# A change to a kernel

A Trainium2 kernel in raw Bass. Each change is traced through the code before it is run; then its result is given, and at the end why.

## The inputs

From the reference program:

~~~python
D_MODEL = 1024
BATCH = 1
SEQ = 128
DEPTH = 2
DEC_BATCH = 1
DEC_SEQ = 256
PAST_LEN = 128
GRID_W = 64
Q_BLOCK = 128
RET_CHUNK = 128
ROPE_BASE = 10000.0
EPS = 1e-6
MLA_HEADS = 8
MLA_NOPE = 64
MLA_ROPE = 32
MLA_V = 64
MLA_Q_LORA = 384
MLA_KV_LORA = 256
GQA_HEADS = 8
GQA_KV_HEADS = 2
GQA_HD = 64
RET_HEADS = 4
RET_DK = 64
RET_DV = 128
DIFF_HEADS = 4
DIFF_D = 64
DIFF_DV = 128
N_BRANCH = 4
BRANCH_W = 512
N_EXPERTS = 32
TOP_K = 4
N_GROUPS = 4
TOPK_GROUPS = 2
EXPERT_FF = 256
SHARED_FF = 256
ROUTE_SCALE = 2.5
IN_COLS = (MLA_Q_LORA + MLA_KV_LORA + MLA_ROPE
           + (GQA_HEADS + 2 * GQA_KV_HEADS) * GQA_HD
           + RET_HEADS * (2 * RET_DK + 2 * RET_DV)
           + DIFF_HEADS * (4 * DIFF_D + DIFF_DV)
           + N_BRANCH * D_MODEL)
kernel_name = "hybrid_diffusion_prefix_trunk_step"
~~~

The reference program's inputs, by name, type and shape:

~~~text
x_prompt: float32 [1, 128, 1024]
x_sample: float32 [1, 256, 1024]
cache_mla_ckv: float32 [1, 2, 128, 256]
cache_mla_kpe: float32 [1, 2, 128, 32]
cache_gqa_k: float32 [1, 2, 128, 2, 64]
cache_gqa_v: float32 [1, 2, 128, 2, 64]
cache_diff_k: float32 [1, 2, 128, 4, 2, 64]
cache_diff_v: float32 [1, 2, 128, 4, 128]
state_ret: float32 [1, 2, 2, 4, 64, 128]
c: float32 [1, 1024]
c_ctx: float32 [1024]
w_mod: float32 [2, 1024, 6144]
b_mod: float32 [2, 6144]
g_pre1: float32 [2, 1024]
g_post1: float32 [2, 1024]
g_pre2: float32 [2, 1024]
g_post2: float32 [2, 1024]
w_in: float32 [2, 1024, 8608]
g_mla_q: float32 [2, 384]
w_mla_uq: float32 [2, 384, 768]
g_mla_kv: float32 [2, 256]
w_mla_ukv: float32 [2, 256, 1024]
g_gqa_q: float32 [2, 64]
g_gqa_k: float32 [2, 64]
ret_decay: float32 [2, 2, 4]
g_ret: float32 [2, 512]
diff_lambda: float32 [2, 4, 64]
g_diff: float32 [2, 128]
w_br: float32 [2, 4, 512, 1024]
w_out: float32 [2, 1024, 1024]
w_router: float32 [2, 1024, 32]
b_router: float32 [2, 32]
w_exp_gu: float32 [2, 32, 1024, 512]
w_exp_down: float32 [2, 32, 256, 1024]
w_sh_gu: float32 [2, 1024, 512]
w_sh_down: float32 [2, 256, 1024]
~~~

## The kernel

This version passes the check below. Parts that the changes do not touch are left out, as marked.

~~~python
import math
from contextlib import ExitStack
import numpy as np
import concourse.bass as bass
from concourse import mybir
P = 128
D = 1024
KD = D // P
T = 3
DEPTH = 2
F32 = mybir.dt.float32
U32 = mybir.dt.uint32
# ... lines 13 to 16 left out
EPS = 1e-6
C = 512
Q_LORA, KV_LORA, M_ROPE, M_NOPE, M_V, M_HEADS = 384, 256, 32, 64, 64, 8
M_HD = M_NOPE + M_ROPE
HALF = M_HEADS // 2
HD, G_HEADS, G_KV = 64, 8, 2
R_HEADS, R_DK, R_DV = 4, 64, 128
F_HEADS, F_DV = 4, 128
NE, TOPK, NG, TOPG, FF = 32, 4, 4, 2, 256
EG = NE // NG
ROUTE_SCALE = 2.5
NBR = 4
BW = 512
SEG = {}
# ... lines 31 to 36 left out
ZC = _at
SEGS = list(SEG)
Z_CQ, Z_CKV, Z_KPE = 0, Q_LORA, Q_LORA + KV_LORA
Z_GQ, Z_GK = SEG["gq"][0], SEG["gkv"][0]
Z_GV = Z_GK + G_KV * HD
Z_RQ = SEG["rqk"][0]
Z_RK = Z_RQ + R_HEADS * R_DK
# ... lines 44 to 46 left out
Z_MERGED = Z_DK
Z_M = Z_RV
GAIN = {}
_at = 0
for _name, _n in (("q", Q_LORA), ("kv", KV_LORA), ("gq", HD), ("gk", HD), ("ret", R_HEADS * R_DV), ("diff", F_DV)):
    GAIN[_name] = slice(_at, _at + _n)
# ... lines 53 to 59 stand in the diff
    k[:, K_ID:K_ID + P] = np.eye(P)
    j, i = np.meshgrid(np.arange(P), np.arange(P), indexing="ij")
# ... lines 62 to 76 left out
            k[:, at_c + t * d:at_c + (t + 1) * d] = cos[t * P:(t + 1) * P].reshape(P, d)
            k[:, at_s + t * d:at_s + (t + 1) * d] = sin[t * P:(t + 1) * P].reshape(P, d)
# ... lines 79 to 84 stand in the diff
        init = 0.8 - 0.6 * math.exp(-0.3 * layer)
        lam[layer] = [init, 1.0 - init]
# ... lines 87 to 89 left out
        self.number, self.taker, self.rank, self.banks, self.before = {}, {}, {}, {}, {}
        self.taken = {"act": 0, "dve": 0}
        self.last = {}
    def add(self, key, taker, bank=None):
        assert key not in self.number
        self.number[key] = len(self.number)
        self.taker[key] = taker
        self.taken[taker] += 1
        self.rank[key] = self.taken[taker]
        self.banks[key] = self.number[key] % 8 if bank is None else bank
        self.before[key] = self.last.get(self.banks[key])
        self.last[self.banks[key]] = key
    def filled(self, key):
        return self.number[key] + 1
    def bank(self, key):
        return self.banks[key]
# ... lines 106 to 110 left out
MAPS = attention_maps()
def plan_jobs():
    jobs = PsumJobs()
# ... lines 114 to 175 left out
    for n in range(NBR):
        for k in range(4):
            jobs.add(("oT", n, k), "dve")
# ... lines 179 to 187 stand in the diff
            jobs.add(("out", c, t), "act")
    for k in range(KD):
# ... lines 190 to 209 left out
NT = NE + MORE + 1
# ... lines 211 to 214 left out
SLOTS = 3
SLOT = KD * C
RAW, HIGHS = 4, 2
PIECE = 4 * C
SPLITS = [("z", s, h) for s in SEGS for h in range(2)]
Z_PIECES = len(SPLITS)
PIECES = SPLITS + [(w, c) for c in range(2) for w in ("uq", "ukv")]
_gates = [p for n in range(NBR) for c in range(2) for p in (("gl", n, c, 0), ("gl", n, c, 1), ("br", n, c, 0))]
_out = [("out", c, h) for c in range(2) for h in range(2)]
SPLITS, PIECES = SPLITS + _gates + _out, PIECES + _gates + _out
OUT_PIECES = len(SPLITS) - len(_out)
PIECE_AT = {key: i for i, key in enumerate(PIECES)}
# ... lines 227 to 229 left out
for _g in ("ma", "mb", "g", "d"):
    for _m in MAPS[_g]:
        for _key in ((("S1", *_m), ("S2", *_m)) if _g == "d" else (_m,)):
# ... lines 233 to 238 stand in the diff
        def sb(name, n, parts=P):
            return ctx.enter_context(nc.sbuf_tensor(name, [parts, n], F32))
        def sb_twice(name, n):
            at = -(-nc.sbuf_base // 32) * 32
            return sb(name, n), nc.alloc_sbuf_tensor_at(f"{name}_split", [P, n], F32R, offset=at)
        const = sb("const", K_N)
        x = sb("x", T * D)
        hT, hTr = sb_twice("hT", KD * T * P)
# ... lines 247 to 259 left out
        rrec = sb("rrec", 10)
        stat = sb("stat", 36)
        rs = sb("rs", 36)
        dec = sb("dec", 32)
        scratch, scratchr = sb_twice("scratch", 7 * HALF * M_HD + (G_HEADS + G_KV) * HD)
# ... lines 265 to 268 left out
        qT, qTr = sb_twice("qT", 2 * 4 * T * P)
        kT, kTr = sb_twice("kT", 2 * 4 * 4 * P)
# ... lines 271 to 281 left out
        kdup = sb("kdup", 4 * G_KV * 2 * HD)
        psum = ctx.enter_context(nc.psum_tensor("psum", [P, 8, C], F32))
        names = ["psum_filled", "act_emptied", "dve_emptied", "params_in", "bmod_in",
# ... lines 285 to 288 left out
                 "dec_ready", "qkfb_ready", "masks_raw", "mask_ready", "state_ready", "state_out", "ro_ready",
                 "do_ready", "gate_ready", "merged_ready", "m_squared", "x_ready", "chosen_ready", "slots_ready", "ones_ready", "gathers", "sp_steps", "table_reset", "slots_out", "table_in", "rows_out", "tables_ready", "summed", "silu_ready",
# ... lines 291 to 297 stand in the diff
        const_in = nc.alloc_semaphore("const_in")
# ... lines 299 to 304 left out
        xv = x[:, :].rearrange("p (t n) -> p t n", t=T)
        hTv = hT[:, :].rearrange("p (k n) -> p k n", k=KD)
# ... lines 307 to 322 left out
        qfb = vm[:, 0:T * R_HEADS * 2 * R_DK].rearrange("p (t h f d) -> p t h f d", t=T, h=R_HEADS, f=2)
        kfb = km[:, :].rearrange("p (t h f d) -> p t h f d", t=T, h=R_HEADS, f=2)
# ... lines 325 to 329 left out
        mask = kdup[:, 0:512].rearrange("p (h n) -> p h n", h=R_HEADS)
        AT = [r.rearrange("p (h n) -> p h n", h=R_HEADS) for r in (PTb[:, 0:512], Pb[:, 0:512], Pb[:, 512:1024])]
        maskb = kdup[:, 512:1024].rearrange("p (h n) -> p h n", h=R_HEADS)
        first_map = Pb[:, :].rearrange("p (s n) -> p s n", s=3)
        second_map = qm[:, 0:2 * T * P].rearrange("p (s n) -> p s n", s=2)
        def split_rows(high, low, k):
            return [v.rearrange("p (k n) -> p k n", k=k) for v in (high, low)]
# ... lines 337 to 343 stand in the diff
        zero_row = kT[:, 2560:2560 + D]
        gp = kT[:, 0:2 * D].rearrange("p (v n) -> p v n", v=2)
        gpost = kT[:, 2 * D:3 * D]
        merged = z[:, :, Z_MERGED:Z_MERGED + D]
        m_row = z[:, :, Z_M:Z_M + D]
        acc = zf[:, 0:3 * D].rearrange("p (t n) -> p t n", t=T)
        xn2 = zf[:, 3 * D:6 * D].rearrange("p (t n) -> p t n", t=T)
# ... lines 351 to 357 left out
        cmpj = zf[:, 7680:10752].rearrange("p (t n) -> p t n", t=T)
# ... lines 359 to 372 left out
        before = earlier.rearrange("p (i j) -> p i j", i=NE)
# ... lines 374 to 400 left out
        def filled(key):
            return S["psum_filled"], J.filled(key)
        def emptied(key):
            return S["act_emptied" if J.taker[key] == "act" else "dve_emptied"], J.rank[key]
        def bank(key, n=C, parts=slice(0, P)):
            return psum[parts, J.bank(key), 0:n]
# ... lines 407 to 434 left out
            def link(ins):
                n[0] += 1
                ins.then_inc(sem, 1)
                eng.wait_ge(sem, n[0])
# ... lines 439 to 490 left out
        with nc.Fori(0, DEPTH) as l:
            with nc.Block() as block:
# ... lines 493 to 562 left out
                def _(pool):
# ... lines 564 to 590 left out
                    for kt in range(4):
                        src = tile_rows(c_gk, Z_GK, G_KV * HD, kt).rearrange("p (k d) -> p k d", d=HD)
# ... lines 593 to 597 left out
                    for t in (1, 2):
                        for at in (Z_DQ, Z_DK):
                            ins = rope(nc.gpsimd, link, t, z[:, t, at:at + 512].rearrange("p (h d) -> p h d", d=HD), rtmp[:, :],
                                       2 * F_HEADS, HD, K_C64, K_S64)
# ... lines 602 to 607 stand in the diff
                        pool.dma_start(so, state_ctx[64 * r:64 * r + 64, :].rearrange("p (h v) -> p h v", h=R_HEADS)
                                       ).then_inc(S["cache_out"], 16)
                    def head_rows(at):
                        return z[:, :, at:at + 512].rearrange("p t (h d) -> p t h d", d=128)
# ... lines 612 to 622 left out
                    nc.gpsimd.memset(zero_row, 0.0).then_inc(S["zeros_ready"], 1)
                    pool.wait_ge(S["zeros_ready"], 1)
                    pool.dma_start(a["y_slots"].rearrange("(p i) n -> p i n", i=NT)[:, NE:, :],
                                   zero_row[:, None, :].to_broadcast([P, NT - NE, D])).then_inc(S["zeros_out"], 16)
                    def fetch_gates(n):
                        for v in range(2):
                            pool.dma_start(gp[:, v, :], spread(a["gate_rows"][n, v])).then_inc(S["gates_in"], 16)
                        pool.dma_start(gpost, spread(rows(a["g_post1" if n == 0 else "g_post2"], l))).then_inc(S["gates_in"], 16)
                    pool.wait_ge(*filled(("R", T - 1)))
                    nc.gpsimd.memset(ones, 1.0).then_inc(S["ones_ready"], 1)
                    pool.wait_ge(*filled(("mgT", 0)))
                    pool.wait_ge(S["zeros_out"], 16)
                    fetch_gates(0)
                    pool.wait_ge(*filled(("gu", "s", 0)))
                    fetch_gates(1)
                    pool.wait_ge(S["table_reset"], 16)
                    pool.wait_ge(S["slots_ready"], 1)
                    for i in range(T * TOPK):
                        pool.indirect_dma_start(a["slot_tokens"], bass.IndirectOffsetOnAxis(ap=slot_u[:, i:i + 1], axis=0),
                                                token_u[:, i // TOPK:i // TOPK + 1], None).then_inc(S["slots_out"], 16)
                    pool.wait_ge(S["slots_out"], 16 * T * TOPK)
# ... lines 644 to 646 left out
                    def gather(tile, e, n):
                        col = tokens[:, tile:tile + 1] if isinstance(tile, int) else tokens[:, bass.ds(tile, 1)]
                        nc.gpsimd.tensor_copy(index[:, e:e + 1], col).then_inc(S[f"index_copied{e}"], 1)
# ... lines 650 to 674 left out
                def _(act):
# ... lines 676 to 698 left out
                    def square_rows(v, junk_rows, sem):
                        for t in range(T):
                            nc.scalar.activation(junk_rows[:, t], v[:, t], ACT.Square,
                                                 accum_out=stat[:, t:t + 1]).then_inc(S[sem], 1)
                    def root(n, site):
                        act.wait_ge(S["var_ready"], site + 1)
                        nc.scalar.activation(rs[:, 0:n], stat[:, 0:n], ACT.Sqrt).then_inc(S["root_ready"], 1)
# ... lines 706 to 708 left out
                    def modulated(name, n):
                        for k in range(KD):
                            act.wait_ge(*filled((name, k)))
                            for v, cols in ((0, slice(0, P)), (1, slice(P, T * P))):
                                ins = nc.scalar.activation(hTv[:, k, cols], psum[:, J.bank((name, k)), cols], ACT.Identity,
                                                           scale=modTv[:, 2 * n + 1, k, v:v + 1], bias=modTv[:, 2 * n, k, v:v + 1])
                            ins.then_inc(S["act_emptied"], 1)
                    def decays():
                        act.wait_ge(S["absx_ready"], 1)
                        nc.scalar.activation(small[:, 8:16], small[:, 0:8], ACT.Exp, scale=-1.0).then_inc(S["expx_ready"], 1)
# ... lines 719 to 721 left out
                        for q in range(4):
                            f = q % 2
                            nc.scalar.activation(dec[:, 4 * q:4 * q + 4], small[:, 32 + 4 * f:36 + 4 * f], ACT.Exp,
                                                 scale=const[:, K_POS + q:K_POS + q + 1])
                        for f in range(2):
                            ins = nc.scalar.activation(dec[64 * f:64 * f + 64, 16:20], small[64 * f:64 * f + 64, 32 + 4 * f:36 + 4 * f],
                                                       ACT.Exp, scale=float(P))
                        ins.then_inc(S["dec_ready"], 1)
# ... lines 730 to 743 stand in the diff
                        act.wait_ge(*filled(("z", s, t)))
                        nc.scalar.activation(z[:, t, at:at + n], bank(("z", s, t), n),
                                             ACT.Silu if s == "rg" else ACT.Copy).then_inc(S["act_emptied"], 1)
                    for j in range(Z_PIECES):
                        _, s, half = SPLITS[j]
# ... lines 749 to 847 left out
                    for t in range(T):
                        act.wait_ge(*filled(("R", t)))
                        for h in range(R_HEADS):
                            ins = nc.scalar.activation(z[:, t, Z_RQ + h * R_DV:Z_RQ + (h + 1) * R_DV],
                                                       psum[:, J.bank(("R", t)), h * R_DV:(h + 1) * R_DV], ACT.Copy,
                                                       accum_out=mu[:, t * 4 + h:t * 4 + h + 1])
# ... lines 854 to 862 left out
                    def gate(n, c, t):
                        i = (n * 2 + c) * T + t
                        act.wait_ge(*filled(("gl", n, c, t)))
# ... lines 866 to 871 stand in the diff
                            for k in range(4):
                                act.wait_ge(*filled(("oT", n, k)))
                                nc.scalar.activation(oT_split[0][:, k], bank(("oT", n, k), 384), ACT.Copy).then_inc(S["oT_high"], 1)
# ... lines 875 to 904 stand in the diff
                        nc.scalar.activation(xn2[:, t, C:], bank(("hrow", t, 1)), ACT.Copy).then_inc(S["act_emptied"], 1)
                    act.wait_ge(*filled(("route",)))
                    nc.scalar.activation(rt[:, R_EXP], bank(("route",), T * NE).rearrange("p (t e) -> p t e", t=T), ACT.Exp,
                                         scale=-1.0).then_inc(S["act_emptied"], 1)
                    act.dma_start(a["slot_tokens"].rearrange("(p i) o -> p (i o)", i=NT), a["no_tokens"]).then_inc(S["table_reset"], 16)
                    for t in range(T):
                        act.wait_ge(*emptied(("hrow", t, 0)))
                        act.wait_ge(*emptied(("hrow", t, 1)))
                        act.dma_start(a["token_rows"][t * P:(t + 1) * P, :], xn2[:, t, :]).then_inc(S["rows_out"], 16)
# ... lines 914 to 928 left out
                    def steps(turn, last=False):
                        for e in range(2):
                            less = LESS["filled"][e] if last else 0
                            if not last:
                                act.wait_ge(*job_filled(turn, e, "xt0"))
                                nc.scalar.activation(xT[:, e, 0:4].rearrange("p k n -> p (k n)"), psum[:, BANK_XT, :],
                                                     ACT.Copy).then_inc(S["act_emptied"], 1)
# ... lines 936 to 939 left out
                            nc.scalar.activation(aT[:, e].rearrange("p f n -> p (f n)"), psum[:, BANK_AT, 0:FF],
                                                 ACT.Copy).then_inc(S["act_emptied"], 1)
                            act.wait_ge(*job_filled(turn, e, "y0", less))
                            act.wait_ge(S[f"y_written{e}"], turn * 16 + 16)
                            nc.scalar.activation(yrow[:, e, 0:C], psum[:, BANK_Y, :], ACT.Copy).then_inc(S["act_emptied"], 1)
# ... lines 945 to 953 stand in the diff
                    link = linker(dve, S["dve_link"])
                    def variance(at, n, count, site):
                        V.tensor_scalar(stat[:, at:at + n], stat[:, at:at + n], 1.0 / count, EPS, ALU.mult,
                                        ALU.add).then_inc(S["var_ready"], 1)
                        one_over_root(n, site)
                    def one_over_root(n, site):
                        dve.wait_ge(S["root_ready"], site + 1)
                        link(V.reciprocal(rs[:, 0:n], rs[:, 0:n]))
                    def empty(key, dst, src):
                        dve.wait_ge(*filled(key))
                        V.tensor_copy(dst, src).then_inc(S["dve_emptied"], 1)
                    dve.wait_ge(S["x_squared"], T)
# ... lines 966 to 979 left out
                    V.scalar_tensor_tensor(small[:, 32:40], rdec[:, :], 0.0, small[:, 40:48], ALU.min, ALU.subtract).then_inc(S["lg_ready"], 1)
# ... lines 981 to 984 left out
                    link(V.tensor_tensor(lamv[:, 4:5], lamv[:, 2:3], lamv[:, 3:4], ALU.subtract))
                    link(V.tensor_tensor(lamv[:, 4:5], lamv[:, 4:5], lamv[:, 6:7], ALU.add))
# ... lines 987 to 993 stand in the diff
                        cols = modrow[:, m * C:(m + 1) * C]
                        V.tensor_tensor(cols, cols, bank(("mod", m), C, slice(0, 2)), ALU.add).then_inc(S["dve_emptied"], 1)
                    empty(("modT",), modT[:, :], bank(("modT",), 4 * KD * 2))
                    dve.wait_ge(*emptied(("modT",)))
                    for n in range(2):
# ... lines 999 to 1012 stand in the diff
                    heads = G_HEADS + G_KV
# ... lines 1014 to 1030 left out
                    def roots_of_heads():
                        dve.wait_ge(S["root_ready"], 2)
                        V.reciprocal(rs[:, 0:36], rs[:, 0:36]).then_inc(S["head_rs"], 1)
                        dve.wait_ge(S["head_rs"], 1)
                    def norm_low_rank(c):
                        at, n, g, done = ((Z_CQ, Q_LORA, "q", "cq_ready"), (Z_CKV, KV_LORA, "kv", "ckv_ready"))[c]
                        for t in range(T):
# ... lines 1038 to 1046 stand in the diff
                        at_seg = SPLITS[j][1:]
                        if at_seg == ("rqk", 0):
# ... lines 1049 to 1064 left out
                    for kt in range(4):
                        src = c_kpe[:, :] if kt == 1 else z[:, (0, None, 1, 2)[kt], Z_KPE:Z_KPE + M_ROPE]
# ... lines 1067 to 1085 left out
                                V.tensor_scalar(out_cols(*key), bank(("O",) + key, HD), rrec[:, s:s + 1], None,
                                                ALU.mult).then_inc(S["dve_emptied"], 1)
# ... lines 1088 to 1099 left out
                            V.tensor_copy(vmv[:, kt, c * HALF:(c + 1) * HALF, :], both[:, :, M_NOPE:]).then_inc(S["dve_emptied"], 1)
# ... lines 1101 to 1110 left out
                            dve.wait_ge(S["cache_out"], 16 * 6)
                        softmax_maps(g)
# ... lines 1113 to 1130 stand in the diff
                    def difference(i):
                        n = P * len(keys_of(m[i][2]))
# ... lines 1133 to 1139 left out
                        V.scalar_tensor_tensor(p1, p2, rrec[:, q + 1:q + 2], p1, ALU.mult, ALU.add).then_inc(S["pd_ready"], 1)
                    for i in range(len(m) + 1):
                        if i < len(m):
                            largest(("S1",) + m[i])
                            largest(("S2",) + m[i])
                        if i >= 1:
# ... lines 1146 to 1151 stand in the diff
                    dve.wait_ge(*filled(("KV", 1)))
                    V.tensor_tensor(state2[0:64], state1[0:64], psum[0:64, J.bank(("KV", 1)), :].rearrange("p (h v) -> p h v", h=R_HEADS),
                                    ALU.add).then_inc(S["dve_emptied"], 1)
                    dve.wait_ge(*filled(("KV", 2)))
                    V.tensor_tensor(state1[64:128], state1[64:128], psum[64:128, J.bank(("KV", 2)), :].rearrange("p (h v) -> p h v", h=R_HEADS),
# ... lines 1157 to 1169 stand in the diff
                    V.tensor_scalar(stat[:, 0:24], stat[:, 0:24], 1.0 / R_DV, EPS, ALU.mult, ALU.add).then_inc(S["var_ready"], 1)
                    dve.wait_ge(S["root_ready"], 3)
                    V.reciprocal(rs[:, 0:24], rs[:, 0:24]).then_inc(S["branch_rs"], 1)
                    def merge(n, c, t):
                        i = GATES.index((n, c, t))
                        dst = merged[:, t, c * C:(c + 1) * C]
                        dve.wait_ge(*emptied(("gl", n, c, t)))
                        dve.wait_ge(*filled(("br", n, c, t)))
                        V.tensor_tensor(dst if n == 0 else gtmp, bank(("br", n, c, t)), gs[i % 4],
                                        ALU.mult).then_inc(S["dve_emptied"], 1)
# ... lines 1180 to 1185 stand in the diff
                            for k in range(4):
# ... lines 1187 to 1223 stand in the diff
                    link(V.tensor_scalar(rt[:, R_SC], rt[:, R_EXP], 1.0, None, ALU.add))
                    link(V.reciprocal(rt[:, R_SC], rt[:, R_SC]))
                    link(V.tensor_tensor(rt[:, R_SEL], rt[:, R_SC], brt[:, None, :].to_broadcast([P, T, NE]), ALU.add))
# ... lines 1227 to 1269 left out
                        V.tensor_tensor(av[:, s], psum[:, gu, FF:2 * FF], silu[:, s], ALU.mult).then_inc(S["dve_emptied"], 1)
# ... lines 1271 to 1326 left out
                    def steps(turn, last=False):
                        for e in range(2):
                            less = LESS["filled"][e] if last else 0
                            if not last:
                                dve.wait_ge(*job_filled(turn, e, "xt1"))
                                V.tensor_copy(xT[:, e, 4:8].rearrange("p k n -> p (k n)"), psum[:, BANK_XT + 1, :]).then_inc(S["dve_emptied"], 1)
# ... lines 1333 to 1336 left out
                            V.tensor_copy(yrow[:, e, C:], psum[:, BANK_Y + 1, :]).then_inc(S["dve_emptied"], 1)
# ... lines 1338 to 1349 stand in the diff
                        if J.before[key] is not None:
                            pe.wait_ge(*emptied(J.before[key]))
                    def multiply(dst, pairs):
# ... lines 1353 to 1355 left out
                    def turn_rows(key, sources, n=P):
                        bank_free(key)
                        for i, src in enumerate(sources):
                            ins = nc.tensor.transpose(psum[0:n, J.bank(key), i * P:(i + 1) * P], src, ident)
                        ins.then_inc(S["psum_filled"], 1)
# ... lines 1361 to 1382 left out
                    def project_split(j, src, k0):
                        key = SPLITS[j]
                        first = key[-1] == 0
                        last = key[-1] == 1 or key[0] == "br"
                        parts = [(src[a], (high(j), piece(key, Wr))[b]) for a, b in ((0, 0), (0, 1), (1, 0))]
                        pe.wait_ge(S["low_ready"], j + 1)
                        for t in range(T):
# ... lines 1390 to 1392 left out
                            for k in range(4):
                                for i, (act_part, w_part) in enumerate(parts):
                                    ins = nc.tensor.matmul(bank(job, piece_size(key)[1]), act_part[:, k0 + k, t * P:(t + 1) * P], w_part[:, k, :],
                                                           start=first and (k, i) == (0, 0), stop=last and (k, i) == (3, 2))
                            if last:
# ... lines 1398 to 1405 stand in the diff
                        turn_rows(("cqT", k), [z[:, t, Z_CQ + k * P:Z_CQ + (k + 1) * P] for t in range(T)])
# ... lines 1407 to 1503 left out
                    for t in range(T):
                        for odd in range(2):
                            key = ("A", t, odd)
                            bank_free(key)
                            for pair in range(2):
                                half, cols = slice(64 * odd, 64 * odd + 64), slice(t * P, (t + 1) * P)
                                ins = multiply(part(key, pair), [(qTv[half, 0, 2 + pair, cols], qTv[half, 0, pair, cols])])
                            ins.then_inc(S["psum_filled"], 1)
                    pe.wait_ge(*emptied(("qfbT", R_HEADS - 1)))
                    pe.wait_ge(S["state_ready"], 1)
                    for t in range(T):
                        bank_free(("R", t))
                        pe.wait_ge(*emptied(("A", t, 1)))
                        for h in range(R_HEADS):
                            pairs = [(AT[t][:, h, :], retained(t, h))]
                            if t:
# ... lines 1520 to 1543 stand in the diff
                    for t in range(T):
                        for c in range(2):
                            turn_rows(("hrow", t, c), [hTv[:, 4 * c + k, t * P:(t + 1) * P] for k in range(4)])
# ... lines 1547 to 1648 left out
def kernel(**inputs):
# ... lines 1650 to 1655 left out
    arrays.update(consts=consts, earlier=earlier, lam_init=lam_init, no_tokens=no_tokens)
# ... lines 1657 to 1659 left out
    a["y_slots"] = nc.dram_tensor("y_slots", (P * NT, D), F32, kind="Internal").ap()
# ... lines 1661 to 1665 left out
~~~

## The check

Each version is built for the chip and then run in the instruction-level simulator with its race detector on. The run must end, and the outputs must be finite and agree with the reference within bounds. A version can fail by a data race, a semaphore race, a deadlock, NaN or inf, wrong values, a read of memory that it has not written, or a refusal by the build. The simulator fills memory that was never written with NaN and refuses most reads of bytes that still belong to an earlier tile. The race detector takes semaphore waits and drains, with what follows from them, as order. Queue order serves between TensorE's matmuls and transposes, except in the row-tile case below; on another engine it does not order a compute instruction's write after an earlier compute instruction's read, whatever the distance. It also counts as data races, when nothing orders them, two engines on one PSUM bank and 32-partition quadrant, reads included; two matmuls from different row tiles of one tiling mode into one bank and quadrant; and two Pool instructions in which different Q7 cores both read or both write the same 16 partitions, the cores being counted from each operand's start partition. A wait on an engine's compute instruction covers its earlier compute instructions. Most reads of SBUF or PSUM bytes last written under another tensor's name are refused, padding included.

## Change 1, to the kernel above

~~~diff
--- before.py
+++ after.py
@@ -53,7 +53,7 @@
     _at += _n
 GAINS = _at
 K_ID, K_DF, K_DB, K_MF, K_MB, K_C64 = 0, 128, 256, 384, 512, 640
-K_S64, K_C32, K_S32, K_POS, K_IOTA, K_N = 768, 896, 960, 1024, 1028, 1060
+K_S64, K_C32, K_S32, K_POS, K_IOTA, K_EPS, K_N = 768, 896, 960, 1024, 1028, 1060, 1061
 RANK_COLS = NE * NE
 def constants():
     k = np.zeros((P, K_N), np.float32)
@@ -79,6 +79,7 @@
     p = np.arange(P)
     k[:, K_POS:K_POS + 4] = np.stack([p + 1, P - p, P - 1 - p, p], 1)
     k[:, K_IOTA:K_IOTA + NE] = np.arange(NE)
+    k[:, K_EPS] = EPS
     earlier = np.broadcast_to((np.arange(NE)[None, :] < np.arange(NE)[:, None]).reshape(1, -1), (P, NE * NE))
     lam = np.zeros((DEPTH, P, 2), np.float32)
     for layer in range(DEPTH):
@@ -179,9 +180,12 @@
         for c in range(2):
             for t in range(T):
                 jobs.add(("gl", n, c, t), "act")
+            if (n, c) == (NBR - 1, 1):
+                for k in range(KD // 2):
+                    jobs.add(("mgT", k), "dve")
             for t in range(T):
                 jobs.add(("br", n, c, t), "dve")
-    for k in range(KD):
+    for k in range(KD // 2, KD):
         jobs.add(("mgT", k), "dve")
     for c in range(2):
         for t in range(T):
@@ -233,6 +237,7 @@
             MAX_AT[_key] = len(MAX_AT) + 1
 GATES = [(n, c, t) for n in range(NBR) for c in range(2) for t in range(T)]
 N_PARAMS = 21
+POST, PRE = 24, 27
 def trunk(nc, a):
     J = JOBS
     with ExitStack() as ctx:
@@ -291,7 +296,7 @@
                  "lam_dots", "lam_exps", "head_normed", "mean_ready", "ret_squared", "branch_rs"]
         names += ["gates_out", "gates_in", "cache_out"] + [f"{n}{i}" for n in ("x_landed", "y_written", "index_copied") for i in range(2)]
         names += [f"y_landed{i}" for i in range(6)]
-        names += ["zeros_ready", "zeros_out", "halves_used", "high_ready", "low_ready", "h_split", "oT_high", "mgT_high"]
+        names += ["dec_scaled", "mixture_rows", "post_root", "pre_root", "zeros_ready", "zeros_out", "halves_used", "high_ready", "low_ready", "h_split", "oT_high", "mgT_high"]
         landed_names = [f"mod_landed{i}" for i in range(SLOTS)] + [f"piece_landed{i}" for i in range(RAW)] + ["gu_landed0", "gu_landed1", "dn_landed0", "dn_landed1"]
         sems = [nc.alloc_semaphore(n) for n in names + landed_names]
         S = dict(zip(names + landed_names, sems))
@@ -337,7 +342,7 @@
         N8 = KD * T * P
         h_split_z = split_rows(qTr[:, 0:N8], kTr[:, 0:N8], KD)
         h_split_gates = split_rows(scratchr[:, 0:N8], hTr[:, :], KD)
-        merged_split = split_rows(hTr[:, :], qTr[:, 0:N8], KD)
+        merged_split = split_rows(hTr[:, :], scratchr[:, 0:N8], KD)
         oT_split = split_rows(qTr[:, 0:N8 // 2], qTr[:, N8 // 2:N8], 4)
         gs = [kTv[:, 0, i] for i in range(4)]
         gtmp = kTv[:, 1, 3]
@@ -602,6 +607,19 @@
                             if (t, at) != (2, Z_DK):
                                 link(ins)
                     ins.then_inc(S["diff_roped"], 1)
+                    pool.wait_ge(*filled(("O",) + MAPS["mb"][-1]))
+                    pool.wait_ge(S["dec_scaled"], 1)
+                    for dst, at, q in ((qfb, Z_RQ, 0), (kfb, Z_RK, 2)):
+                        src = z[:, :, at:at + R_HEADS * R_DK].rearrange("p t (h d) -> p t h d", h=R_HEADS)
+                        for f in range(2):
+                            decay = dec[:, None, 4 * (q + f):4 * (q + f) + 4, None].to_broadcast([P, T, R_HEADS, R_DK])
+                            ins = nc.gpsimd.tensor_tensor(dst[:, :, :, f, :], src, decay, ALU.mult)
+                    ins.then_inc(S["qkfb_ready"], 1)
+                    pool.wait_ge(S["masks_raw"], 1)
+                    for m, at in ((mask, K_MF), (maskb, K_MB)):
+                        link(nc.gpsimd.tensor_tensor(m, m, const[:, None, at:at + P].to_broadcast([P, R_HEADS, P]), ALU.mult))
+                    link(nc.gpsimd.tensor_tensor(mask, mask, maskb, ALU.add))
+                    nc.gpsimd.tensor_scalar(mask, mask, R_DK ** -0.5, None, ALU.mult).then_inc(S["mask_ready"], 1)
                     pool.wait_ge(*emptied(("KV", 0)))
                     for r in range(2):
                         so = out["state_ret"][0][bass.ds(l, 1)].rearrange("o r h k v -> (o r) k h v")[r]
@@ -730,14 +748,14 @@
                         act.wait_ge(S["lam_dots"], 1)
                         nc.scalar.activation(lamv[:, 2:4], lamv[:, 0:2], ACT.Exp).then_inc(S["lam_exps"], 1)
                     decays()
-                    act.wait_ge(S["modT_ready"], 1)
-                    modulated("h1", 0)
                     def split_high(j):
                         act.wait_ge(*landed(SPLITS[j]))
                         act.wait_ge(*(piece_used(SPLITS[j - HIGHS]) if j >= HIGHS else filled(("mod", 11))))
                         nc.scalar.activation(high(j), piece(SPLITS[j]), ACT.Copy).then_inc(S["high_ready"], 1)
                     for j in range(HIGHS):
                         split_high(j)
+                    act.wait_ge(S["modT_ready"], 1)
+                    modulated("h1", 0)
                     act.wait_ge(S["gates_out"], 32)
                     def empty_z(s, t):
                         at, n = SEG[s]
@@ -866,6 +884,10 @@
                         if i >= 4:
                             act.wait_ge(*emptied(("br", *GATES[i - 4])))
                         nc.scalar.activation(gs[i % 4], bank(("gl", n, c, t)), ACT.Sigmoid).then_inc(S["act_emptied"], 1)
+                    def merged_high(k0, k1):
+                        for k in range(k0, k1):
+                            act.wait_ge(*filled(("mgT", k)))
+                            nc.scalar.activation(merged_split[0][:, k], bank(("mgT", k), 384), ACT.Copy).then_inc(S["mgT_high"], 1)
                     for j in range(Z_PIECES, OUT_PIECES):
                         kind, n, c, half = SPLITS[j]
                         if (kind, c, half) == ("gl", 0, 0):
@@ -875,30 +897,39 @@
                         if (kind, half) == ("gl", 1):
                             gate(n, c, 0)
                             gate(n, c, 1)
+                        if (kind, n, c) == ("br", NBR - 1, 1):
+                            merged_high(0, KD // 2)
                         split_high(j + HIGHS)
                         if (kind, half) == ("gl", 1):
                             gate(n, c, 2)
-                    for k in range(KD):
-                        act.wait_ge(*filled(("mgT", k)))
-                        nc.scalar.activation(merged_split[0][:, k], bank(("mgT", k), 384), ACT.Copy).then_inc(S["mgT_high"], 1)
+                    merged_high(KD // 2, KD)
                     def empty_out(c, t):
                         act.wait_ge(*filled(("out", c, t)))
                         nc.scalar.activation(m_row[:, t, c * C:(c + 1) * C], bank(("out", c, t)), ACT.Copy).then_inc(S["act_emptied"], 1)
+                    def row_root(v, junk_row, col, sem):
+                        link(nc.scalar.activation(junk_row, v, ACT.Square, accum_out=stat[:, col:col + 1]))
+                        nc.scalar.activation(rs[:, col:col + 1], stat[:, col:col + 1], ACT.Sqrt, scale=1.0 / D,
+                                             bias=const[:, K_EPS:K_EPS + 1]).then_inc(S[sem], 1)
+                    def post_root(t):
+                        act.wait_ge(*emptied(("out", 1, t)))
+                        row_root(m_row[:, t], merged[:, t], POST + t, "post_root")
+                    def pre_root(t):
+                        act.wait_ge(S["x_ready"], t + 1)
+                        row_root(xv[:, t], cmpj[:, t], PRE + t, "pre_root")
                     for j in range(OUT_PIECES, len(SPLITS)):
                         _, c, half = SPLITS[j]
                         if half:
-                            empty_out(c, 0)
-                            empty_out(c, 1)
-                        if j + HIGHS < len(SPLITS):
+                            for t in range(T):
+                                if t == 2 and c == 0:
+                                    split_high(j + HIGHS)
+                                empty_out(c, t)
+                                if c == 1:
+                                    post_root(t)
+                                    if t:
+                                        pre_root(t - 1)
+                        elif j + HIGHS < len(SPLITS):
                             split_high(j + HIGHS)
-                        if half:
-                            empty_out(c, 2)
-                    act.wait_ge(*emptied(("out", 1, T - 1)))
-                    square_rows(m_row, merged, "x_squared")
-                    root(T, 3)
-                    act.wait_ge(S["x_ready"], 1)
-                    square_rows(xv, cmpj, "x_squared")
-                    root(T, 4)
+                    pre_root(T - 1)
                     modulated("h2", 1)
                     for t in range(T):
                         act.wait_ge(*filled(("hrow", t, 1)))
@@ -945,9 +976,9 @@
                     with act.Fori(0, turns - 1) as turn:
                         steps(turn)
                     steps(turns - 1, last=True)
-                    act.wait_ge(S["summed"], T * TOPK)
-                    square_rows(acc, cmpj, "x_squared")
-                    root(T, 5)
+                    for t in range(T):
+                        act.wait_ge(S["summed"], (t + 1) * TOPK)
+                        row_root(acc[:, t], xn2[:, t], POST + t, "post_root")
                 @block.vector
                 def _(dve):
                     V = nc.vector
@@ -987,7 +1018,7 @@
                     link(V.tensor_scalar(lamv[:, 5:6], lamv[:, 4:5], -1.0, None, ALU.mult))
                     link(V.tensor_scalar(gains[:, GAIN["diff"]], gains[:, GAIN["diff"]], lamv[:, 7:8], None, ALU.mult))
                     dve.wait_ge(S["dec_ready"], 1)
-                    link(V.tensor_scalar(dec[:, 8:16], dec[:, 8:16], R_DK ** -0.5, None, ALU.mult))
+                    V.tensor_scalar(dec[:, 8:16], dec[:, 8:16], R_DK ** -0.5, None, ALU.mult).then_inc(S["dec_scaled"], 1)
                     dve.wait_ge(S["bmod_in"], 16)
                     for m in range(12):
                         dve.wait_ge(*filled(("mod", m)))
@@ -999,14 +1030,13 @@
                         g = gpre[:, n * KD:(n + 1) * KD, None].to_broadcast([P, KD, 2])
                         ins = V.scalar_tensor_tensor(modTv[:, 2 * n + 1], modTv[:, 2 * n + 1], 1.0, g, ALU.add, ALU.mult)
                     ins.then_inc(S["modT_ready"], 1)
-                    def split_activations(parts, done):
+                    def split_activations(parts, first):
                         high_part, low_part = parts
                         for k in range(KD):
-                            if done == 1:
+                            if first:
                                 dve.wait_ge(*emptied(("h1", k)))
                             link(V.tensor_copy(high_part[:, k], hTv[:, k]))
-                            ins = V.tensor_tensor(low_part[:, k], hTv[:, k], high_part[:, k].bitcast(F32), ALU.subtract)
-                        ins.then_inc(S["h_split"], 1)
+                            V.tensor_tensor(low_part[:, k], hTv[:, k], high_part[:, k].bitcast(F32), ALU.subtract).then_inc(S["h_split"], 1)
                     def split_low(j):
                         dve.wait_ge(S["high_ready"], j + 1)
                         V.tensor_tensor(piece(SPLITS[j], Wr), piece(SPLITS[j]), high(j).bitcast(F32), ALU.subtract).then_inc(S["low_ready"], 1)
@@ -1038,9 +1068,9 @@
                             v = z[:, t, at:at + n]
                             ins = V.scalar_tensor_tensor(v, v, rsv[:, t, c:c + 1], gains[:, GAIN[g]], ALU.mult, ALU.mult)
                         ins.then_inc(S[done], 1)
-                    split_activations(h_split_z, 1)
-                    for j in range(HIGHS):
-                        split_low(j)
+                    split_low(0)
+                    split_activations(h_split_z, True)
+                    split_low(1)
                     for j in range(Z_PIECES):
                         if j + HIGHS < Z_PIECES:
                             split_low(j + HIGHS)
@@ -1113,18 +1143,6 @@
                     for b in range(2):
                         empty(("gkT", b), kTv[:, 0, b, :], bank(("gkT", b)))
                     softmax_maps("g")
-                    for dst, at, q in ((qfb, Z_RQ, 0), (kfb, Z_RK, 2)):
-                        src = z[:, :, at:at + R_HEADS * R_DK].rearrange("p t (h d) -> p t h d", h=R_HEADS)
-                        for f in range(2):
-                            decay = dec[:, None, 4 * (q + f):4 * (q + f) + 4, None].to_broadcast([P, T, R_HEADS, R_DK])
-                            ins = V.tensor_tensor(dst[:, :, :, f, :], src, decay, ALU.mult)
-                    ins.then_inc(S["qkfb_ready"], 1)
-                    chunk = dec[:, 16:20, None].to_broadcast([P, R_HEADS, R_DV])
-                    dve.wait_ge(S["masks_raw"], 1)
-                    link(V.tensor_tensor(mask, mask, const[:, None, K_MF:K_MF + P].to_broadcast([P, R_HEADS, P]), ALU.mult))
-                    link(V.tensor_tensor(maskb, maskb, const[:, None, K_MB:K_MB + P].to_broadcast([P, R_HEADS, P]), ALU.mult))
-                    link(V.tensor_tensor(mask, mask, maskb, ALU.add))
-                    link(V.tensor_scalar(kdup[:, 0:512], kdup[:, 0:512], R_DK ** -0.5, None, ALU.mult))
                     for b in range(4):
                         empty(("dkT", b), kTv[:, 1, b, :], bank(("dkT", b)))
                     m = MAPS["d"]
@@ -1146,6 +1164,7 @@
                             difference(i - 1)
                     for j in range(Z_PIECES, Z_PIECES + HIGHS):
                         split_low(j)
+                    chunk = dec[:, 16:20, None].to_broadcast([P, R_HEADS, R_DV])
                     link(V.tensor_tensor(state1, state0v, chunk, ALU.mult))
                     link(V.tensor_copy(state2, state0v))
                     empty(("KV", 0), state_ctx[:, :], bank(("KV", 0)))
@@ -1157,13 +1176,14 @@
                                     ALU.add).then_inc(S["dve_emptied"], 1)
                     dve.wait_ge(*emptied(("KV", 2)))
                     V.tensor_copy(state1[0:64], state0v[0:64]).then_inc(S["state_ready"], 1)
+                    dve.wait_ge(S["mask_ready"], 1)
                     for t in range(T):
                         for odd in range(2):
                             key = ("A", t, odd)
                             dve.wait_ge(*filled(key))
                             V.tensor_tensor(AT[t][:, odd::2], bank(key, 2 * P).rearrange("p (h n) -> p h n", h=2), mask[:, odd::2],
                                             ALU.mult).then_inc(S["dve_emptied"], 1)
-                    split_activations(h_split_gates, 2)
+                    split_activations(h_split_gates, False)
                     dve.wait_ge(*emptied(("R", T - 1)))
                     V.tensor_scalar(mu[:, :], mu[:, :], -1.0 / R_DV, None, ALU.mult).then_inc(S["mean_ready"], 1)
                     dve.wait_ge(S["ret_squared"], 1)
@@ -1180,6 +1200,11 @@
                         dve.wait_ge(*emptied(("br", n, c, t)))
                         if n:
                             link(V.tensor_tensor(dst, dst, gtmp, ALU.add))
+                    def merged_low(k0, k1):
+                        for k in range(k0, k1):
+                            dve.wait_ge(S["mgT_high"], k + 1)
+                            V.tensor_tensor(merged_split[1][:, k], bank(("mgT", k), 384), merged_split[0][:, k].bitcast(F32),
+                                            ALU.subtract).then_inc(S["dve_emptied"], 1)
                     for j in range(Z_PIECES, OUT_PIECES):
                         kind, n, c, half = SPLITS[j]
                         if (kind, c, half) == ("gl", 0, 0):
@@ -1187,37 +1212,41 @@
                                 dve.wait_ge(S["oT_high"], 4 * n + k + 1)
                                 V.tensor_tensor(oT_split[1][:, k], bank(("oT", n, k), 384), oT_split[0][:, k].bitcast(F32),
                                                 ALU.subtract).then_inc(S["dve_emptied"], 1)
+                        if (kind, n, c) == ("br", NBR - 1, 1):
+                            merged_low(0, KD // 2)
                         if kind == "br":
                             merge(n, c, 0)
                             merge(n, c, 1)
                         split_low(j + HIGHS)
                         if kind == "br":
                             merge(n, c, 2)
-                    V.tensor_copy(rrec[:, 0:1], merged[:, 0, 0:1]).then_inc(S["merged_ready"], 1)
-                    for k in range(KD):
-                        dve.wait_ge(S["mgT_high"], k + 1)
-                        V.tensor_tensor(merged_split[1][:, k], bank(("mgT", k), 384), merged_split[0][:, k].bitcast(F32),
-                                        ALU.subtract).then_inc(S["dve_emptied"], 1)
+                            if n == NBR - 1:
+                                V.tensor_copy(rrec[:, c:c + 1], merged[:, 0, 0:1]).then_inc(S["merged_ready"], 1)
+                    merged_low(KD // 2, KD)
                     for j in range(OUT_PIECES + HIGHS, len(SPLITS)):
                         split_low(j)
-                    def residual(rows_m, n, site):
+                    def post_gains(n):
                         dve.wait_ge(S["gates_in"], 48 * (n + 1))
                         for v in range(2):
                             ins = V.tensor_tensor(gp[:, v], gp[:, v], gpost, ALU.mult)
                         link(ins)
-                        dve.wait_ge(S["x_squared"], T * (2 if n == 0 else 4))
-                        variance(0, T, D, site)
-                        for t in range(T):
-                            ins = V.scalar_tensor_tensor(rows_m[:, t], rows_m[:, t], rs[:, t:t + 1], gp[:, min(t, 1)], ALU.mult, ALU.mult)
-                        link(ins)
-                        V.tensor_tensor(xv, xv, rows_m, ALU.add).then_inc(S["x_ready"], 1)
-                        dve.wait_ge(S["x_ready"], n + 1)
-                    residual(m_row, 0, 3)
-                    dve.wait_ge(S["x_squared"], 3 * T)
-                    variance(0, T, D, 4)
-                    for t in range(T):
-                        ins = V.tensor_scalar(xn2[:, t], xv[:, t], rs[:, t:t + 1], None, ALU.mult)
-                    ins.then_inc(S["xn_ready"], 1)
+                    def residual(rows_m, n, t):
+                        dve.wait_ge(S["post_root"], n * T + t + 1)
+                        r = rs[:, POST + t:POST + t + 1]
+                        link(V.reciprocal(r, r))
+                        link(V.scalar_tensor_tensor(rows_m[:, t], rows_m[:, t], r, gp[:, min(t, 1)], ALU.mult, ALU.mult))
+                        V.tensor_tensor(xv[:, t], xv[:, t], rows_m[:, t], ALU.add).then_inc(S["x_ready"], 1)
+                    def pre_norm(t):
+                        dve.wait_ge(S["pre_root"], t + 1)
+                        r = rs[:, PRE + t:PRE + t + 1]
+                        link(V.reciprocal(r, r))
+                        V.tensor_scalar(xn2[:, t], xv[:, t], r, None, ALU.mult).then_inc(S["mixture_rows"], 1)
+                    post_gains(0)
+                    for t in range(T):
+                        residual(m_row, 0, t)
+                        if t:
+                            pre_norm(t - 1)
+                    pre_norm(T - 1)
                     for t in range(T):
                         empty(("hrow", t, 0), xn2[:, t, 0:C], bank(("hrow", t, 0)))
                     dve.wait_ge(*emptied(("route",)))
@@ -1338,12 +1367,15 @@
                     with dve.Fori(0, turns - 1) as turn:
                         steps(turn)
                     steps(turns - 1, last=True)
+                    post_gains(1)
                     for i in range(T * TOPK):
                         dve.wait_ge(S[f"y_landed{i % 6}"], 16 * (i // 6 + 1))
                         V.scalar_tensor_tensor(acc[:, i // TOPK], ybuf[:, i % 6], weight[:, i:i + 1], acc[:, i // TOPK], ALU.mult,
                                                ALU.add).then_inc(S["summed"], 1)
                         dve.wait_ge(S["summed"], i + 1)
-                    residual(acc, 1, 5)
+                        if i % TOPK == 1 and i > TOPK:
+                            residual(acc, 1, i // TOPK - 1)
+                    residual(acc, 1, T - 1)
                 @block.tensor
                 def _(pe):
                     def bank_free(key):
@@ -1398,8 +1430,9 @@
                                 ins.then_inc(S["psum_filled"], 1)
                         if not last:
                             ins.then_inc(S["halves_used"], 1)
-                    pe.wait_ge(S["h_split"], 1)
                     for j in range(Z_PIECES):
+                        if j < 2:
+                            pe.wait_ge(S["h_split"], 4 * (j + 1))
                         project_split(j, h_split_z, 4 * SPLITS[j][-1])
                     pe.wait_ge(S["cq_ready"], 1)
                     for k in range(3):
@@ -1520,24 +1553,28 @@
                                 pairs.append((qfbT[:, h, t * P:(t + 1) * P], (state1, state2)[t - 1][:, h, :]))
                             ins = multiply(part(("R", t), h), pairs)
                         ins.then_inc(S["psum_filled"], 1)
+                    def turn_merged(c):
+                        pe.wait_ge(S["merged_ready"], c + 1)
+                        for k in range(4 * c, 4 * c + 4):
+                            turn_rows(("mgT", k), [merged[:, t, k * P:(k + 1) * P] for t in range(T)])
                     for n in range(NBR):
                         if n >= 2:
                             pe.wait_ge(S["head_normed"], n - 1)
                         for k in range(4):
                             turn_rows(("oT", n, k), [z[:, t, OUT_COLS[n] + k * P:OUT_COLS[n] + (k + 1) * P] for t in range(T)])
-                        pe.wait_ge(S["h_split"], 2)
+                        pe.wait_ge(S["h_split"], 2 * KD)
                         for c in range(2):
                             for half in range(2):
                                 project_split(SPLIT_AT["gl", n, c, half], h_split_gates, 4 * half)
+                            if (n, c) == (NBR - 1, 1):
+                                turn_merged(0)
                             pe.wait_ge(*emptied(("oT", n, 3)))
                             project_split(SPLIT_AT["br", n, c, 0], oT_split, 0)
-                    pe.wait_ge(S["merged_ready"], 1)
-                    for k in range(KD):
-                        turn_rows(("mgT", k), [merged[:, t, k * P:(k + 1) * P] for t in range(T)])
+                    turn_merged(1)
                     pe.wait_ge(*emptied(("mgT", KD - 1)))
                     for j in range(OUT_PIECES, len(SPLITS)):
                         project_split(j, merged_split, 4 * SPLITS[j][-1])
-                    pe.wait_ge(S["xn_ready"], 2)
+                    pe.wait_ge(S["mixture_rows"], T)
                     for k in range(KD):
                         turn_rows(("h2", k), [xn2[:, t, k * P:(k + 1) * P] for t in range(T)])
                     pe.wait_ge(*emptied(("h2", KD - 1)))
~~~

### Trace

1. The hunks, in diff order.
- Constants gain the column K_EPS=1060, K_N=1061, written by the host.
- plan_jobs moves mgT 0..3 ahead of br(3,1,*); mgT 4..7 stay after.
- POST, PRE = 24, 27 name columns of stat and rs (36 wide).
- Semaphores dec_scaled, mixture_rows, post_root and pre_root appear.
- merged_split's low half moves from qTr to scratchr.
- Pool takes the qfb/kfb decay products and the mask products from DVE.
- ACT does split_high(0..1) before modulated("h1").
- merged_high is cut into two parts; roots become per row (row_root).
- DVE drops links and squares; h_split counts per k; merged_low is cut; merged_ready counts twice; residual and pre_norm are per row.
- PE waits on h_split at 4, 8 and 16, and turn_merged(0) sits between gl(3,1) and br(3,1).

2. PSUM plan. Is the job order equal to the engine order? PE runs gl(3,1,0..2), turn_merged(0), br(3,1,*), turn_merged(1). The plan says the same. DVE at the piece ("br",3,1) runs merged_low(0,4), then merges 0, 1 and 2, so dve_emptied ranks follow. With default banks, mgT0's predecessor is eight jobs back: gl(3,0,1). For mgT2 it is br(3,0,0), for br(3,1,0) it is br(3,0,2), for mgT4 gl(3,1,2). Each is emptied without waiting on its successor, so no cycle arises here.

3. Can the two merged halves deadlock? turn_merged(0) waits merged_ready ≥ 1, raised after merge(3,0,2). ACT reaches merged_high(0,4) after gate(3,1,2), whose wait is br GATES[19]=(3,0,1), already emptied. DVE waits mgT_high 1..4. ACT then does split_high(out 0,1), which waits for piece br(3,1) to be used; PE's br(3,1) needs only low_ready from the earlier trip at gl(3,1,0). The chain advances.

4. Overwritten split buffers. merged_high writes hTr and merged_low writes scratchr while both still form h_split_gates. Are gl(3,1) matmuls finished? ACT waits filled(("mgT", k)), a PE increment behind them, and a wait covers earlier instructions of that engine; DVE follows through mgT_high. qTr stays with oT_split for br(3,1), which is why the low half moved. The size fits: N8=3072 against scratch 7·4·96+640=3328.

5. What else waits on mgT 0? Its meaning has changed: formerly it came after one merged_ready, raised once every merge had ended; now it comes before br(3,1) is even multiplied. The printed Pool code, not in any hunk, has:
`pool.wait_ge(*filled(("mgT", 0)))`, `pool.wait_ge(S["zeros_out"], 16)`, `fetch_gates(0)`.
fetch_gates(0) does `pool.dma_start(gp[:, v, :], ...)` with `gp = kT[:, 0:2 * D]`, that is columns 0..2047, and gpost in columns 2048..3071.

6. Who still uses those columns? `gs = [kTv[:, 0, i] for i in range(4)]`: kT is 2·4·4·128=4096 wide and kTv[:, 0, i] takes 512 columns each, so gs fills 0..2047, exactly gp. gtmp, kTv[:, 1, 3], is 3584..4095 and is outside. For n=3, c=1 the gate indices are i=21, 22, 23, so ACT wrote gs[1], gs[2], gs[3] with sigmoids. DVE reads them in merge(3,1,t): `bank(("br", n, c, t)), gs[i % 4]`, after `dve.wait_ge(*filled(("br", n, c, t)))`.

7. Is there any order between that DMA and those reads? Pool's last waits before the fetch are filled(("R",2)), filled(("mgT",0)) and zeros_out; zeros_out is from the zero-row DMA, long before. None of them follows br(3,1). mgT 0 is filled when its three transposes end; merge(3,1,0) needs mgT 1..3, merged_high/low and a split projection of 12 matmuls per t first. So the DMA write into gp is issued well before the reads and nothing orders them. Even ACT's gate(3,1,2) writing gs[3] (waiting only on gl(3,1,2), filled earlier) is not ordered before the fetch. Nor does the DMA start late by rule, and here the reader's side gives the issuer no ordering. The finding stands: a write-after-read race on kT columns 512..2047, and a write-write one at gs[3]. If the bytes land first, gates for branch 3 become gate rows as well.

8. Did the passing form really close this? There turn_rows(("mgT",0)) waited merged_ready, raised by a DVE copy after the last merge, so filled(mgT 0) implied every gs read. The move of mgT removed exactly that implication.

9. Remaining places, briefly. Pool's qfb/kfb products write disjoint f slices; they wait on O of the last mb map and on dec_scaled, DVE's last dec write printed. The mask chain is linked, mask_ready is awaited by DVE before AT. All operands are SBUF, which GpSimd may use. The second 512 columns of kdup are multiplied through maskb before the add, linked.

10. h_split: j=0 uses k 0..3 and waits 4; j=1 waits 8; the second split ends at 16=2·KD. Each increment is on the subtraction, behind the linked copy. ACT's split_high(0..1) wait on mod 11 and DMA landings, neither depending on h1, so the earlier place is harmless.

11. Rows. row_root links the Square before the Sqrt reads stat; bias is const column 1060, written by the host load. x_ready runs 1..3, then the second residual continues it; post_root's counts 3+t+1 match n·T+t+1. mixture_rows reaches 3=T, matching PE. Columns 24..29 fit in 36. x_squared keeps only its first T. Whether the left-out lines wait on old totals cannot be seen.

12. Weighing. The only fault found is the fetch_gates(0) DMA, released by mgT 0, against gs still read by merge(3,1,*). It arises in the first layer, on every schedule, since no wait joins the two. Wrong gate values may follow, but the race detector should speak first. The forecast is a data race on kT.

Verdict before the run: it fails with a data race (chance of passing: 4 in 100).

### Result

The version failed with a data race.

~~~text
RaceCondition: Single-core race (core 0)
WRITE(kT) without proper synchronization with prior op WRITE(kT) which is Activation instruction #364, but this WRITE is only synchronized with Activation instructions through #362. The current op is SDMA packets on SWDGE queue 0 (qPoolDynamic) engines 0,1,2,3,4,5,6,7,8,9,10,11,12,13,14,15 (#11 on engine 0).
Prior Instruction I-2031 : ACT Activation wait:S[dve_emptied]>=151 out=[dt.float32@kT_set+512:[[4096, 128], [1, 512]]] in=[dt.float32@psum_set+1024:[[4096, 128], [1, 512]], 0, 1, 0] func=ActivationFunctionType.Sigmoid  update:S[act_emptied]++1
Current Instruction I-942 :  PL DMACopy wait:S[zeros_out]>=16 out=[dt.float32@kT_set:[[4096, 128], [1, 1024]]] in=[dt.float32@gate_rows_set:[[0, 128], [1, 1024]]] queue=qPoolDynamic mode=Copy oob_is_err=True cce_op=AluOpType.bypass single_packet=False ant_dge_precooked=False  update:S[gates_in]+=16
~~~

## Trying a fix

Steps 5 to 7 found this: I-942 is the v=0 DMA of fetch_gates(0), and I-2031 (#364) is gate(3,1,0) writing gs[1] at kT+512. Pool must wait for mgT KD // 2, which follows merged_ready 2 and thus every merge and gate.

~~~diff
--- before.py
+++ after.py
@@ -649,5 +649,5 @@
                     pool.wait_ge(*filled(("R", T - 1)))
                     nc.gpsimd.memset(ones, 1.0).then_inc(S["ones_ready"], 1)
-                    pool.wait_ge(*filled(("mgT", 0)))
+                    pool.wait_ge(*filled(("mgT", KD // 2)))
                     pool.wait_ge(S["zeros_out"], 16)
                     fetch_gates(0)
~~~

turn_merged(1) fills mgT 4 only after merged_ready reaches 2. DVE raises that after merge(3,1,2), and each merge waited for its gate, so all writes and reads of gs precede the DMA. No deadlock follows: gates_in is first awaited in post_gains(0), after the merges. The count comes from the plan and no space changes. The risk left is a second fault in left-out lines that this race hid, such as an old total; passing is likely. Chance of passing: 85 in 100.

The patched version passed the check.

The run confirms that this wait closes the race and that no further fault shows in the simulator; the patched version was not run on a chip. It cures the fault and keeps change 1 whole: the gate fetch again follows the merges, as before the change. "Pool must wait for mgT KD // 2" is too strong: a wait on `merged_ready` ≥ 2 also puts every use of gs before the DMA. No other printed wait names mgT 0 outright.

## Why change 1 failed

The deciding rule is the check's: overlapping accesses by two engines, or by an engine and a DMA, of which at least one is a write, need an order that semaphore waits or drains give. Before change 1, `turn_rows(("mgT", 0), ...)` followed the only `merged_ready`, raised behind the last merge, and that protected the gs columns. A chip could be harmed too: the Trainium skill's overview page calls unsynchronised access to the same memory a real hazard, and gate rows could replace sigmoids before the merges read them (not run).

The trace in hindsight. The forecast before the first run was right. Steps 5 to 7 decided it, and step 8 names what protected the lines before.

Step 7 is false in "waiting only on gl(3,1,2)": for i = 23 `gate` also waits `emptied(("br", *GATES[i - 4]))`, that is br(3,0,1). It names a write-write race at gs[3] alone; that write is unordered too, but the message shows the race at gs[1].

Step 3 is false in "needs only low_ready": PE also waits `emptied(("oT", n, 3))` before br(3,1). Step 1 is false in "DVE drops links and squares" as to the squares: the `square_rows` calls that the diff removes are ACT's, and DVE only waited on their count.

Step 6 rested on the left-out layout of kTv; the message's offset agrees with it. Step 11 leaves old totals in left-out lines open. The patched version, with one wait altered, settles that doubt and those on deadlock and counts for the simulator.

To carry over. When a job is moved earlier in a plan, find every wait on that job on other engines, DMA issuers included, and check whether each relied on what used to precede it, such as the last use of a buffer about to be overwritten.
